# Sharing one residual stage, with its sum-of-squares tile and prepare step, across the column pairs of the MLP down projection

A Trainium2 kernel in Tile, reviewed for correctness before it was run.

## The reference

~~~python
import jax, jax.numpy as jnp
from jax import lax
import numpy as np
D_MODEL = 2048
BATCH = 1
SEQ = 256
DEPTH = 2
CHUNK = 64
Q_BLOCK = 128
N_MIXERS = 2
CONV_WIDTH = 31
N_HEADS = 16
QK_NOPE_DIM = 128
QK_ROPE_DIM = 64
V_HEAD_DIM = 128
Q_LORA_RANK = 512
KV_LORA_RANK = 512
D_FF = 4 * D_MODEL
ROPE_THETA = 10000.0
NORM_EPS = 1e-6
LN_EPS = 1e-5
N_CONV_LAYERS = (DEPTH + 1) // 2
N_MLA_LAYERS = DEPTH // 2
kernel_name = "hybrid_conformer_conv_mla_sqrelu_trunk"
def rms_norm(x, g):
    xf = x.astype(jnp.float32)
    y = xf * lax.rsqrt(jnp.mean(xf * xf, axis=-1, keepdims=True) + NORM_EPS)
    return (y * g.astype(jnp.float32)).astype(x.dtype)
def layer_norm(x, g, b):
    xf = x.astype(jnp.float32)
    mu = jnp.mean(xf, axis=-1, keepdims=True)
    xc = xf - mu
    var = jnp.mean(xc * xc, axis=-1, keepdims=True)
    y = xc * lax.rsqrt(var + LN_EPS) * g.astype(jnp.float32) + b.astype(jnp.float32)
    return y.astype(x.dtype)
def conv_module(h, w_pw1, b_pw1, w_dw, b_dw, ln_g, ln_b, w_pw2, b_pw2):
    u = h @ w_pw1 + b_pw1
    a, gate = jnp.split(u, 2, axis=-1)
    u = a * jax.nn.sigmoid(gate)
    u = lax.conv_general_dilated(
        u, w_dw[:, None, :].astype(u.dtype), window_strides=(1,),
        padding=[(CONV_WIDTH - 1, 0)],
        dimension_numbers=("NWC", "WIO", "NWC"),
        feature_group_count=D_MODEL) + b_dw
    u = jax.nn.silu(layer_norm(u, ln_g, ln_b))
    return u @ w_pw2 + b_pw2
def rope_tables(positions):
    inv_freq = ROPE_THETA ** (-jnp.arange(0, QK_ROPE_DIM, 2, dtype=jnp.float32) / QK_ROPE_DIM)
    ang = positions.astype(jnp.float32)[..., None] * inv_freq
    return jnp.cos(ang), jnp.sin(ang)
def apply_rope(x, cos, sin):
    xf = x.astype(jnp.float32)
    x1, x2 = jnp.split(xf, 2, axis=-1)
    out = jnp.concatenate([x1 * cos - x2 * sin, x2 * cos + x1 * sin], axis=-1)
    return out.astype(x.dtype)
def mla(h, cos, sin, w_in, q_norm_g, kv_norm_g, w_q_up, w_kv_up, w_o):
    B, S, _ = h.shape
    down = h @ w_in
    c_q, c_kv, k_pe = jnp.split(down, [Q_LORA_RANK, Q_LORA_RANK + KV_LORA_RANK], axis=-1)
    q = (rms_norm(c_q, q_norm_g) @ w_q_up).reshape(B, S, N_HEADS, QK_NOPE_DIM + QK_ROPE_DIM)
    q_nope, q_pe = jnp.split(q, [QK_NOPE_DIM], axis=-1)
    q_pe = apply_rope(q_pe, cos[:, :, None, :], sin[:, :, None, :])
    k_pe = apply_rope(k_pe, cos, sin)
    kv = (rms_norm(c_kv, kv_norm_g) @ w_kv_up).reshape(B, S, N_HEADS, QK_NOPE_DIM + V_HEAD_DIM)
    k_nope, v = jnp.split(kv, [QK_NOPE_DIM], axis=-1)
    n_blk = S // Q_BLOCK
    qn_blocks = q_nope.reshape(B, n_blk, Q_BLOCK, N_HEADS, QK_NOPE_DIM).transpose(1, 0, 2, 3, 4)
    qp_blocks = q_pe.reshape(B, n_blk, Q_BLOCK, N_HEADS, QK_ROPE_DIM).transpose(1, 0, 2, 3, 4)
    k_chunk = jnp.arange(S) // CHUNK
    scale = (QK_NOPE_DIM + QK_ROPE_DIM) ** -0.5
    def attend_block(args):
        blk, qn, qp = args
        s = (jnp.einsum('bqhd,bkhd->bhqk', qn, k_nope)
             + jnp.einsum('bqhr,bkr->bhqk', qp, k_pe)).astype(jnp.float32) * scale
        q_chunk = (blk * Q_BLOCK + jnp.arange(Q_BLOCK)) // CHUNK
        mask = k_chunk[None, :] <= q_chunk[:, None]
        s = jnp.where(mask[None, None], s, -jnp.inf)
        p = jax.nn.softmax(s, axis=-1).astype(v.dtype)
        return jnp.einsum('bhqk,bkhd->bqhd', p, v)
    o = lax.map(attend_block, (jnp.arange(n_blk), qn_blocks, qp_blocks))
    o = o.transpose(1, 0, 2, 3, 4).reshape(B, S, N_HEADS * V_HEAD_DIM)
    return o @ w_o
def sq_relu_mlp(h, w1, w2):
    return jnp.square(jax.nn.relu(h @ w1)) @ w2
def setup_inputs(seed: int = 0) -> dict:
    key = jax.random.key(seed)
    ks = iter(jax.random.split(key, 32))
    f32 = jnp.float32
    def dense(shape, fan_in):
        return jax.random.normal(next(ks), shape, f32) * (fan_in ** -0.5)
    def gain(shape):
        return 1.0 + 0.02 * jax.random.normal(next(ks), shape, f32)
    def bias(shape):
        return 0.02 * jax.random.normal(next(ks), shape, f32)
    Nc, Nm, D = N_CONV_LAYERS, N_MLA_LAYERS, D_MODEL
    x = jax.random.normal(next(ks), (BATCH, SEQ, D), f32)
    positions = jnp.broadcast_to(jnp.arange(SEQ, dtype=jnp.int32)[None, :], (BATCH, SEQ))
    return {
        "x": x,
        "positions": positions,
        "norm_mixer_g": gain((DEPTH, D)),
        "norm_mlp_g": gain((DEPTH, D)),
        "conv_w_pw1": dense((Nc, D, 2 * D), D),
        "conv_b_pw1": bias((Nc, 2 * D)),
        "conv_w_dw": dense((Nc, CONV_WIDTH, D), CONV_WIDTH),
        "conv_b_dw": bias((Nc, D)),
        "conv_ln_g": gain((Nc, D)),
        "conv_ln_b": bias((Nc, D)),
        "conv_w_pw2": dense((Nc, D, D), D),
        "conv_b_pw2": bias((Nc, D)),
        "mla_w_in": dense((Nm, D, Q_LORA_RANK + KV_LORA_RANK + QK_ROPE_DIM), D),
        "mla_q_norm_g": gain((Nm, Q_LORA_RANK)),
        "mla_kv_norm_g": gain((Nm, KV_LORA_RANK)),
        "mla_w_q_up": dense((Nm, Q_LORA_RANK, N_HEADS * (QK_NOPE_DIM + QK_ROPE_DIM)), Q_LORA_RANK),
        "mla_w_kv_up": dense((Nm, KV_LORA_RANK, N_HEADS * (QK_NOPE_DIM + V_HEAD_DIM)), KV_LORA_RANK),
        "mla_w_o": dense((Nm, N_HEADS * V_HEAD_DIM, D), N_HEADS * V_HEAD_DIM),
        "mlp_w1": dense((DEPTH, D, D_FF), D),
        "mlp_w2": dense((DEPTH, D_FF, D), D_FF),
        "final_norm_g": gain((D,)),
    }
def reference(x, positions, norm_mixer_g, norm_mlp_g,
              conv_w_pw1, conv_b_pw1, conv_w_dw, conv_b_dw, conv_ln_g, conv_ln_b,
              conv_w_pw2, conv_b_pw2,
              mla_w_in, mla_q_norm_g, mla_kv_norm_g, mla_w_q_up, mla_w_kv_up, mla_w_o,
              mlp_w1, mlp_w2, final_norm_g):
    cos, sin = rope_tables(positions)
    for layer in range(DEPTH):
        j = layer // N_MIXERS
        h = rms_norm(x, norm_mixer_g[layer])
        if layer % N_MIXERS == 0:
            x = x + conv_module(h, conv_w_pw1[j], conv_b_pw1[j], conv_w_dw[j], conv_b_dw[j],
                                conv_ln_g[j], conv_ln_b[j], conv_w_pw2[j], conv_b_pw2[j])
        else:
            x = x + mla(h, cos, sin, mla_w_in[j], mla_q_norm_g[j], mla_kv_norm_g[j],
                        mla_w_q_up[j], mla_w_kv_up[j], mla_w_o[j])
        h = rms_norm(x, norm_mlp_g[layer])
        x = x + sq_relu_mlp(h, mlp_w1[layer], mlp_w2[layer])
    return rms_norm(x, final_norm_g)
_drawn_inputs = setup_inputs
def setup_inputs(seed=0):
    import zlib
    import numpy as np
    out = dict(_drawn_inputs(seed))
    spreads = {}
    factors = {'norm_mixer_g': 4.019,
     'conv_b_pw1': 4.105,
     'conv_ln_g': 3.94,
     'conv_ln_b': 4.626,
     'conv_b_pw2': 2.671,
     'mla_q_norm_g': 8.0,
     'mla_kv_norm_g': 8.0,
     'final_norm_g': 2.905}
    for name, (base, spread) in spreads.items():
        noise = np.random.default_rng([zlib.crc32(name.encode()), seed]).standard_normal(out[name].shape)
        drawn = base * np.exp(spread * noise) if base else spread * noise
        out[name] = __import__('jax').numpy.asarray(drawn.astype(out[name].dtype))
    for name, factor in factors.items():
        out[name] = (out[name] * factor).astype(out[name].dtype)
    return out
~~~

## The kernel before

This version read memory that it had not written, or went out of bounds:

~~~text
RuntimeError: Attempt to read data for sbuf tensor ssq_476_3871 (id: 411) accessed memory that's partially uninitialized
~~~

Parts that the change does not touch are left out, as marked.

~~~python
import math
from contextlib import ExitStack
from fractions import Fraction
import concourse.bass as bass
import concourse.tile as tile
from concourse import mybir
from concourse._compat import with_exitstack
from concourse.masks import make_identity
F32 = mybir.dt.float32
F32R = mybir.dt.float32r
BF16 = mybir.dt.bfloat16
I32 = mybir.dt.int32
AF = mybir.ActivationFunctionType
ALU = mybir.AluOpType
AX = mybir.AxisListType
P = 128
D = 2048
KC = D // P
T = 2
S = T * P
FF = 4 * D
NB = 512
NNB = D // NB
W = 31
PAD = W - 1
H = 16
DN = 128
DR = 64
DV = 128
QR = 512
KR = 512
CHUNK = 64
HALVES = 2
PAD_CONST = 24
PAD_SMALL = 32
PAD_RIGHT = 48
PAD_KV = 8
PAD_O = 56
WB = 6
LOOK = WB // 2 - 1
LAST_PE = 22
SIDE = 2
LAST_SIDE = (3, 6, 4)
JOIN = 14
LEAD = 7
REST = (16, 18, 22)
LAST_REST = (20, 17, 0)
FILL_AT = (5, 15)
SEVENS = (1, 3, 5, 7, 9, 11, 12)
N_WARM = 14
N_WARM_LN = (8, 26, 14)
EPS = 1e-6
LN_EPS = 1e-5
SCALE = (DN + DR) ** -0.5
NEG = -1.0e30
TWO_PI = 2.0 * math.pi
def two_pi_parts(n, bits=6):
    rest = Fraction("6.283185307179586476925286766559005768394338798750")
    parts, lsb = [], Fraction(1, 8)
    for _ in range(n):
        q = (rest // lsb) * lsb
        parts.append(float(q))
        rest -= q
        lsb /= 1 << bits
    return parts
PI_PARTS = two_pi_parts(9)
# ... lines 67 to 93 left out
):
    nc = tc.nc
    PSUM = bass.MemoryType.PSUM
    const = ctx.enter_context(tc.tile_pool(name="const", bufs=1))
    main = ctx.enter_context(tc.tile_pool(name="main", bufs=1))
    wpool = ctx.enter_context(tc.tile_pool(name="wpool", bufs=2))
    small = ctx.enter_context(tc.tile_pool(name="small", bufs=2))
    psum, psum_cx = {}, [ExitStack()]
    def repool(name, **banks):
# ... lines 103 to 105 left out
        for kind, n in banks.items():
            psum[kind] = psum_cx[0].enter_context(tc.tile_pool(name=kind + name, bufs=n, space=PSUM, reuse_waits="tile"))
    ctx.callback(lambda: psum_cx[0].close())
    const.tile([P, PAD_CONST], F32, name="pad_const")
    small.tile([P, PAD_SMALL], F32, tag="pad_small", name="pad_small", bufs=1)
    edge = ctx.enter_context(tc.tile_pool(name="edge", bufs=1, side="right"))
    pad_right = edge.tile([P, PAD_RIGHT], F32, name="pad_right")
# ... lines 113 to 117 left out
    def acc_tile():
        return psum["acc"].tile([P, NB], F32, tag="acc", name=nm("acc"))
    def tr_tile():
        return psum["tr"].tile([P, NB], F32, tag="tr", name=nm("tr")) if "tr" in psum else acc_tile()
    def load(srcs, nj):
        raw = wpool.tile([P, nj, sum(src.shape[-1] for src in srcs)], F32, tag="raw", name=nm("raw"), bufs=3)
# ... lines 124 to 128 left out
    def split_half(raw, h, eng):
        _, nj, cols = raw.shape
        js = slice(h * nj // 2, (h + 1) * nj // 2)
        hi = wpool.tile([P, nj // 2, cols], F32R, tag="hi", name=nm("hi"), bufs=WB)
        lo = wpool.tile([P, nj // 2, cols], F32R, tag="lo", name=nm("lo"), bufs=WB)
# ... lines 134 to 162 left out
    def rsqrt(ms, n, eps, name):
        v = small.tile([P, n], F32, tag=f"v{name}", name=nm("v"))
        y = small.tile([P, n], F32, tag=f"y{name}", name=nm("y"))
        t = small.tile([P, n], F32, tag=f"t{name}", name=nm("t"))
# ... lines 167 to 173 left out
    def warm(fn):
        w = small.tile([P, 1], F32, tag="warm", name=nm("warm"))
# ... lines 176 to 180 left out
    def rms_rstd(ssq, n_parts, dim, name):
        ms = small.tile([P, T], F32, tag=f"ms{name}", name=nm("ms"))
# ... lines 183 to 188 left out
    def to_T(src, k0, hi, lo, gain, pt=None):
        pt = pt if pt is not None else tr_tile()
        for j in range(2):
            for t in range(T):
# ... lines 193 to 203 left out
    xs = main.tile([P, T, D], F32, name="xs")
# ... lines 205 to 212 left out
    ident = const.tile([P, P], F32, name="ident")
    make_identity(nc, ident)
    def stage_rows(pool, srcs, queue):
        stage = pool.tile([P, P], F32, tag="stage", name=nm("stage"), bufs=6)
# ... lines 217 to 227 left out
    vecs = const.tile([P, n_vecs], F32, name="vecs")
    vecs2 = const.tile([P, n_vecs2], F32, name="vecs2")
# ... lines 230 to 234 left out
    def right_pool(name, bufs):
        xt_cx[0].close()
        xt_cx[0] = ExitStack()
        return xt_cx[0].enter_context(tc.tile_pool(name=name, bufs=bufs, side="right", reuse_waits="tile"))
    ctx.callback(lambda: xt_cx[0].close())
    def open_xt(name):
        pool = right_pool(name, 1)
        xt[:] = [
            pool.tile([P, KC // NNB, 2 * S], F32R, name=nm("xt")) for _ in range(NNB)
# ... lines 244 to 248 left out
    scratch = main.tile([P, NB], F32, name="scratch")
    xh_kt = lambda k, t: xh(k)[:, t * P : (t + 1) * P]
    xl_kt = lambda k, t: xl(k)[:, t * P : (t + 1) * P]
    def residual_stage(last, gain, r_scale=None):
        ssq = small.tile([P, T, NNB], F32, tag="ssq", name=nm("ssq")) if last else None
        def add(n, ps, t):
# ... lines 255 to 257 left out
            else:
# ... lines 259 to 261 left out
                )
        def prepare(n, only=None):
            sl = slice(n * NB, (n + 1) * NB)
            if last:
                if gain is not None:
                    for j in range(2):
                        to_T(xs, 4 * n + 2 * j, xh, xl, gain)
                for t in range(T) if only is None else [only]:
                    nc.scalar.activation(scratch, xs[:, t, sl], AF.Square, accum_out=ssq[:, t, n : n + 1])
        return ssq, add, prepare
    def product_A(w, k_lo, nk, hi, lo, add, prepare, blocks=range(NNB), due=(), finish=None, before=None):
        due = list(due)
        for n in blocks:
            ps = [acc_tile() for _ in range(T)]
            n_end = 3 if finish is not None and n == blocks[-1] else 0
            wjs = []
            def products(u, t):
# ... lines 279 to 281 left out
            for u in range(nk // 4):
                wjs.append(load_split([rows(w, k_lo + 4 * u, 4, n * NB, NB)], 4))
                if u < nk // 4 - n_end:
                    for j in range(4):
# ... lines 286 to 288 left out
                while due:
                    prepare(due.pop(0))
                if u == 0 and n_end:
                    before()
            if n_end:
                for t in range(T):
                    for u in range(nk // 4 - n_end, nk // 4):
                        products(u, t)
                    add(n, ps, t)
                    prepare(n, t)
                    finish(t)
            else:
                for t in range(T):
                    add(n, ps, t)
                due.append(n)
        while due:
            prepare(due.pop(0))
    NPAIR = FF // P // HALVES // 2
    LAST_SEVEN = max(SEVENS)
    N_SEVEN = len(SEVENS)
# ... lines 309 to 313 left out
        def __init__(self, prep, run, after=(), flush=False):
            self.prep, self.run, self.after, self.flush = prep, run, after, flush
    def hi_lo(n):
        return [wpool.tile([P, n, NB], F32R, tag=c, name=nm(c), bufs=WB) for c in ("hi", "lo")]
    def split_into(parts, src):
        nc.scalar.activation(parts[0], src, AF.Copy)
        nc.vector.tensor_tensor(parts[1], src, parts[0].bitcast(F32), op=ALU.subtract)
    def stream(units, todo):
        raws, parts, late = {}, {}, []
        def start(u):
            if u < len(units):
                raws[u] = load([units[u].src], units[u].nj)
        chunks = [(u, c) for u, unit in enumerate(units) for c in range(len(unit.chunks))]
        done = [0]
        def prep():
            n = done[0]
            if n == len(chunks):
                return
            done[0] += 1
            u, c = chunks[n]
            held = late[:]
            late.clear()
            if units[u].chunks[c].flush:
                while held:
                    held.pop(0)()
            more = units[u].chunks[c].prep(raws[u], parts.setdefault(u, {}))
            if more is not None:
                late.append(more)
            for fn in held:
                fn()
            if c == units[u].last_read:
                start(u + 3)
        for u in range(3):
            start(u)
        for n, (u, c) in enumerate(chunks):
            while done[0] < min(n + WB, len(chunks)):
                prep()
                if todo:
                    todo.pop(0)()
            if done[0] == len(chunks):
                while late:
                    late.pop(0)()
            chunk = units[u].chunks[c]
            chunk.run(parts[u])
            todo += chunk.after
        while todo:
            todo.pop(0)()
    def mlp(layer, ssq, next_gain, finish=None, before=None, last_w1=None):
        w1, w2 = mlp_w1[layer], mlp_w2[layer]
        units, nkh = [], FF // P // HALVES
        r2 = small.tile([P, T], F32, tag="r2", name=nm("r2"))
        out_ssq, pre = [], []
        def up_unit(hs, c0, u, ps, after):
            def chunk(h):
                def prep(raw, parts):
                    parts[h] = hi_lo(2)
                    split_into(parts[h], raw[:, 2 * h : 2 * h + 2, :])
                def run(parts):
                    if not ps:
                        ps.extend(acc_tile() for _ in range(4))
                    wh, wl = parts.pop(h)
                    for j in range(2):
                        k = 4 * u + 2 * h + j
                        for b in range(4):
                            bs = slice(b * P, (b + 1) * P)
                            nc.tensor.matmul(ps[b], wh[:, j, bs], xhl(k), start=k == 0, stop=False)
                            nc.tensor.matmul(ps[b][:, :S], wl[:, j, bs], xh(k), start=False, stop=k == KC - 1)
                return Chunk(prep, run, after if h == 1 else [])
            unit = Unit(rows(w1, 4 * u, 4, c0, NB), 4, [chunk(h) for h in range(2)])
            unit.last_read = 1
            return unit
        def up_steps(mp, hs, p, ps, b2):
            held = {}
            def square():
                v = mp.tile([P, 2, S], F32, tag="v", name=nm("v"), bufs=2)
                for b in range(2):
                    nc.scalar.activation(v[:, b, :], ps[2 * b2 + b][:, S:], AF.Copy)
                for b in range(2):
                    nc.vector.tensor_tensor(v[:, b, :], ps[2 * b2 + b][:, :S], v[:, b, :], op=ALU.add)
                if p in SEVENS:
                    f = mp.tile([P, 8, P], F32, tag="W", name=nm("W"), bufs=1)
                    nc.vector.scalar_tensor_tensor(
                        out=f[:, 0:4, :].rearrange("p (b t) n -> p b (t n)", b=2), in0=v, scalar=0.0, in1=v,
                        op0=ALU.max, op1=ALU.mult,
                    )
                    nc.gpsimd.tensor_tensor(
                        f[:, 4:6, :], f[:, 0:1, :].broadcast_to([P, 2, P]), f[:, 1:3, :], op=ALU.subtract
                    )
                    nc.gpsimd.tensor_tensor(f[:, 6, :], f[:, 1, :], f[:, 5, :], op=ALU.subtract)
                    nc.gpsimd.tensor_tensor(f[:, 7, :], f[:, 3, :], f[:, 6, :], op=ALU.subtract)
                    held["src"], shape, tag, n = f[:, 1:8, :], [P, 7, P], "s", N_SEVEN
                else:
                    nc.vector.scalar_tensor_tensor(out=v, in0=v, scalar=0.0, in1=v, op0=ALU.max, op1=ALU.mult)
                    held["src"], shape, tag, n = v, [P, 2, S], "g", NPAIR - N_SEVEN
                held["hl"] = [mp.tile(shape, F32R, tag=tag + c, name=nm(tag + c), bufs=n) for c in "hl"]
            def part():
                hs[p] = held["hl"]
                split_into(hs[p], held["src"])
            return square, part
        def down_units(mp, hs, hf, n2):
            last = hf == HALVES - 1
            nssq, _, prepare = residual_stage(last, next_gain, r2)
            if last:
                if not out_ssq:
                    out_ssq.append(nssq)
                nssq = out_ssq[0]
            na, nb = 2 * n2, 2 * n2 + 1
            banks, seen = {}, set()
            outs = {(1, nb): "P2", (1, na): "Q3", (0, nb): "P4", (0, na): "Q0"}
            tail = last and n2 == NNB // 2 - 1 and finish is not None
            kept = []
            def xs_add(n, src, t):
                sl = slice(n * NB, (n + 1) * NB)
                nc.vector.scalar_tensor_tensor(
                    out=xs[:, t, sl], in0=src, scalar=r2[:, t : t + 1], in1=xs[:, t, sl], op0=ALU.mult, op1=ALU.add
                )
            def mm(name, sh, sl, mh, ml, stop):
                if name not in banks:
                    banks[name] = acc_tile()
                mm3(banks[name], sh, sl, mh, ml, name not in seen, stop)
                seen.add(name)
            def plain(p, k, part, n, t):
                gh, gl = (a[:, k, t * P : (t + 1) * P] for a in hs[p])
                bs = n - na
                mm(outs[t, n], gh, gl, part[0][:, bs, :], part[1][:, bs, :], p == NPAIR - 1 and k == 1)
            def early():
                s1, s5 = (mp.tile([P, NB], F32, tag="v", name=nm("v"), bufs=2) for _ in range(2))
                uv = mp.tile([P, 2, NB], F32, tag="W", name=nm("W"), bufs=1)
                u, v = uv[:, 0, :], uv[:, 1, :]
                def first():
                    nc.scalar.activation(s1, banks["P1"], AF.Copy)
                    nc.scalar.activation(s5, banks["Q5"], AF.Copy)
                    nc.vector.tensor_tensor(u, s1, banks["Q6"], op=ALU.subtract)
                    nc.vector.tensor_tensor(v, u, banks["Q7"], op=ALU.subtract)
                def second():
                    xs_add(nb, s1, 1)
                    xs_add(nb, v, 0)
                    nc.gpsimd.tensor_tensor(u, s5, u, op=ALU.subtract)
                    nc.gpsimd.tensor_tensor(v, s5, v, op=ALU.subtract)
                def third():
                    xs_add(na, u, 1)
                    xs_add(na, v, 0)
                return [first, second, third]
            def end():
                for t, n in ((0, nb), (1, nb), (1, na), (0, na)):
                    xs_add(n, banks[outs[t, n]], t)
                if last:
                    pre.extend((prepare, n) for n in (na, nb))
            def finale():
                before(nssq)
                for t in range(T):
                    for n in (nb, na):
                        for p, parts in kept:
                            for k in range(2):
                                plain(p, k, parts[k], n, t)
                        xs_add(n, banks[outs[t, n]], t)
                        prepare(n, t)
                    finish(nssq, t)
            def next_prepare():
                if pre:
                    fn, n = pre.pop(0)
                    fn(n)
            def plain_unit(p):
                def chunk(k):
# ... lines 478 to 480 left out
                    def run(parts):
                        if tail and p > LAST_SEVEN:
                            if k == 0:
                                kept.append((p, parts))
                            if p == NPAIR - 1 and k == 1:
                                finale()
                            return
# ... lines 488 to 490 left out
                    after = []
                    if k == 1 and p > LAST_SEVEN + 1:
                        after = [next_prepare]
                    if k == 1 and p == NPAIR - 1 and not tail:
                        after = after + [end]
                    return Chunk(prep, run, after)
                return [chunk(k) for k in range(2)], 1
            def seven_unit(p):
                x, tt = [], []
                gh_gl = lambda f: (a[:, f, :] for a in hs[p])
                def run(names):
                    def fn(parts):
                        for name, f, key, i in names:
                            part = parts[key]
                            mm(name, *gh_gl(f), part[0][:, i, :], part[1][:, i, :],
                               p == LAST_SEVEN and name in ("P1", "Q5", "Q6", "Q7"))
                    return fn
                def one(raw, parts):
                    x.append(raw.rearrange("p j (b n) -> p (j b) n", b=2))
                    tt.append(mp.tile([P, 2, NB], F32, tag="T", name=nm("T"), bufs=1))
                    parts["one"] = hi_lo(1)
# ... lines 512 to 519 left out
                    parts["t13"] = hi_lo(2)
                    split_into(parts["t13"], tt[0])
                    for i in range(2):
                        nc.vector.tensor_tensor(tt[0][:, i, :], tt[0][:, 0, :], x[0][:, 2 + i, :], op=ALU.add)
                def t24(raw, parts):
                    parts["t24"] = hi_lo(2)
                    return lambda: split_into(parts["t24"], tt[0])
                return [
                    Chunk(one, run([("P1", A11, "one", 0)]), flush=True),
                    Chunk(two, run([("Q3", S4, "two", 0), ("P2", A12, "two", 1)])),
                    Chunk(t13, run([("Q5", S1, "t13", 0), ("Q7", S3, "t13", 1)])),
                    Chunk(
                        t24, run([("Q6", S2, "t24", 0), ("P4", A22, "t24", 1)]),
                        [lambda: todo_early()] if p == LAST_SEVEN else [],
                    ),
                ], 2
            def todo_early():
                todo[:0] = early()
            made = []
            for p in range(NPAIR):
                chunks, last_read = seven_unit(p) if p in SEVENS else plain_unit(p)
                unit = Unit(rows(w2, hf * nkh + 2 * p, 2, na * NB, 2 * NB), 2, chunks)
                unit.last_read = last_read
                made.append(unit)
            return made
        with ExitStack() as cx:
            mp = cx.enter_context(tc.tile_pool(name=f"mp{layer}", bufs=1, reuse_waits="tile"))
            todo = []
            def norm():
                r = rms_rstd(ssq, NNB, D, "n")
                nc.vector.tensor_tensor(r2, r, r, op=ALU.mult)
            for hf in range(HALVES):
                hs = {}
                for g in range(nkh // 4):
                    ps = []
                    for u in range(KC // 4):
                        after = []
                        if u == KC // 4 - 1:
                            (sa, pa), (sb, pb) = (up_steps(mp, hs, 2 * g + b2, ps, b2) for b2 in range(2))
                            after = [sa, sb, pa, pb]
                            if g == nkh // 4 - 1 and hf == 0:
                                after.append(norm)
                            if g == nkh // 4 - 1 and hf == HALVES - 1 and last_w1 is not None:
                                after.append(last_w1)
                        units.append(up_unit(hs, (hf * nkh + 4 * g) * P, u, ps, after))
                for n2 in range(NNB // 2):
                    units += down_units(mp, hs, hf, n2)
            with tc.manual_schedule():
                stream(units, todo)
            for fn, n in pre:
                fn(n)
            return out_ssq[0]
    with ExitStack() as cx:
        cv = cx.enter_context(tc.tile_pool(name="cv", bufs=1, reuse_waits="tile"))
        cv2 = cx.enter_context(tc.tile_pool(name="cv2", bufs=2, reuse_waits="tile"))
        ln_g = vecs2[:, 0:KC]
        ln_b = vecs2[:, KC : 2 * KC]
        g_q = vecs2[:, 2 * KC : 2 * KC + QR // P]
        g_kv = vecs2[:, 2 * KC + QR // P :]
        NW = W * KC // 4
        w_dw = cv.tile([P, W * KC], F32, name="w_dw")
        vecs_rows = stage_rows(cv, vec_rows, nc.scalar)
        xn = cv.tile([P, T, D], F32, tag="tok", name="xn")
        b2 = cv.tile([P, D], F32, name="b2")
        cn = cv.tile([P, T, D], F32, tag="tok", name="cn")
        sh = cv.tile([P, KC, S], F32R, name="sh")
        sl_ = cv.tile([P, KC, S], F32R, name="sl_")
        stats = cv.tile([P, T, KC // 2, 6], F32, name="stats")
        UC = 2
        NU = UC * KC
        raws, wjs = {}, {}
        def conv_load(n):
            if n < NU:
                c, k = n // UC, n % UC * 8
                raws[n] = load(
                    [rows(conv_w_pw1[0], k, 8, c * P, P), rows(conv_w_pw1[0], k, 8, D + c * P, P)], 8
                )
            elif n < NU + KC // 2:
                raws[n] = load([rows(conv_w_pw2[0], 2 * (n - NU), 2, 0, 2 * NB)], 2)
        def conv_half(n, h):
            if n < NU + KC // 2:
                wjs[n, h] = split_half(raws[n], h, nc.gpsimd if 0 < n + h and (n, h) < (NU + 1, 1) else nc.vector)
        def conv_split(n):
            conv_half(n, 0)
            conv_half(n, 1)
        def conv_w(n, j):
            half = raws[n].shape[1] // 2
            hi, lo = wjs[n, j // half]
            return hi[:, j % half, :], lo[:, j % half, :]
        def conv_mm(c, k0, nk=4):
            for k in range(k0, k0 + nk):
                wh, wl = conv_w(UC * c + k // 8, k % 8)
                for b in range(2):
                    bs = slice(b * P, (b + 1) * P)
                    o = pss[c][b][:, :S]
                    nc.tensor.matmul(o, wh[:, bs], xh(k), start=k == 0, stop=False)
                    nc.tensor.matmul(o, wh[:, bs], xl(k), start=False, stop=False)
                    nc.tensor.matmul(o, wl[:, bs], xh(k), start=False, stop=k == KC - 1)
        pss, ubs, pcs, cas, cts, sides, left = {}, {}, {}, {}, {}, {}, {}
        rest = lambda c: LAST_REST[c - KC + 3] if c > KC - 4 else REST[min(c, 2)]
        n_side = lambda c: LAST_SIDE[c - KC + 3] if c > KC - 4 else SIDE
        tap = lambda c, w: w_dw[:, w * KC + c : w * KC + c + 1]
        def sum_tile():
            return psum["sum"].tile([P, NB], F32, tag="sum", name=nm("sum"))
        def ca_part(c):
            if c // 2 not in cas:
                cas[c // 2] = cv2.tile([P, 2 * S], F32, tag="ca", name=nm("ca"))
            return cas[c // 2][:, c % 2 * S : (c % 2 + 1) * S]
        def glu(c):
            ub = ubs[c] = cv2.tile([P, PAD + S], F32, tag="ub", name=nm("ub"), bufs=3)
            (nc.vector if c == KC - 1 else nc.gpsimd).memset(ub[:, 0:PAD], 0.0)
            sg = cv2.tile([P, S], F32, tag="sg", name=nm("sg"), bufs=1)
# ... lines 632 to 637 left out
            else:
                vb = cv2.tile([P, S], F32, tag="vb", name=nm("vb"), bufs=1)
                nc.scalar.activation(vb, va[:, :S], AF.Identity, bias=b_pw1[:, c : c + 1])
                nc.gpsimd.tensor_tensor(ub[:, PAD:], vb, sg, op=ALU.mult)
        def product(c, w):
            pr = cv2.tile([P, S], F32, tag="tp", name=nm("tp"), bufs=sum(LAST_SIDE))
            nc.scalar.activation(pr, ubs[c][:, w : w + S], AF.Copy, scale=tap(c, w))
            return pr
        def diag(c, w):
            dg = cv2.tile([P, P], F32, tag="dg", name=nm("dg"), bufs=LAST_PE)
# ... lines 648 to 655 left out
        def start_sum(c):
# ... lines 657 to 663 left out
            else:
                pcs[c] = acc_tile()[:, :S]
                o = sum_tile()[:, :S]
                last_sum.append(o)
                last_products(0, LAST_PE // 2)
                w = LAST_PE
# ... lines 670 to 680 left out
        def dve_tap(c):
            w = left[c].pop(0)
            out = pcs[c]
            if w is None:
                nc.vector.tensor_tensor(out, out, sides[c][0], op=ALU.add)
                return
            if c == KC - 1 and w == LAST_PE + n_side(c):
                nc.vector.tensor_scalar(
                    out, ubs[c][:, w : w + S], scalar1=tap(c, w), scalar2=b_dw[:, c : c + 1],
# ... lines 690 to 692 left out
            if not left[c]:
                if c == KC - 1:
                    half = cv2.tile([P, S], F32, tag="half", name=nm("half"), bufs=1)
# ... lines 696 to 704 left out
        def dve_taps(c, fill):
            n, last = 0, turns.get("last")
            lead = 0 if c in (0, KC - 1) else LEAD
            while sum(len(v) for v in left.values()) > rest(c):
                ready = [k for k in sorted(left) if left[k] and (k < c or n >= lead)]
                if not ready:
                    break
                if ready[-1] == KC - 1 and len(left[KC - 1]) == 1 and len(ready) > 1:
                    ready.pop()
                k = next((k for k in ready[:2] if k != last), None)
                if fill and (k is None or n >= FILL_AT[c == KC - 1]):
                    fill.pop(0)()
                if k is None:
                    k = ready[0]
                dve_tap(k)
                if c == KC - 1 and k == KC - 3 and not left[k]:
                    to_tokens(k)
                    last_products(LAST_PE // 2, LAST_PE)
                last = turns["last"] = k
                n += 1
            while fill:
# ... lines 726 to 735 left out
        def ln_stats(c):
            fill = []
            if c % 2 == 1:
                ct = cts[c // 2]
                for t in range(T):
                    fill.append(
                        lambda t=t: nc.vector.bn_stats(stats[:, t, c // 2, :], ct[:, t * S : (t + 1) * S])
                    )
                fill.append(lambda: nc.scalar.activation(
                    cn[:, :, (c - 1) * P : (c + 1) * P], ct.rearrange("p (t n) -> p t n", t=T), AF.Copy
                ))
# ... lines 747 to 750 left out
        for i in range(4):
            w_rows.append(cv.tile([P, P], F32, tag="stage", name=nm("stage"), bufs=6))
# ... lines 753 to 757 left out
        with tc.manual_schedule():
            warm(AF.Sqrt)
            xst = cv.tile([P, NNB, 6], F32, name="xst")
            xsq = cv.tile([P, 2], F32, name="xsq")
            xmv = cv.tile([P, 2], F32, name="xmv")
            ms0 = cv.tile([P, T], F32, name="ms0")
# ... lines 764 to 851 left out
            mv = small.tile([P, T, 2], F32, tag="mv", name=nm("mv"))
# ... lines 853 to 885 left out
            NP = KC // 2
# ... lines 887 to 891 left out
            for m in range(NP):
# ... lines 893 to 896 left out
                for j in range(2):
                    k = 2 * m + j
                    wh, wl = conv_w(NU + m, j)
                    for b in range(2):
                        bs = slice(b * NB, (b + 1) * NB)
                        for t in range(T):
                            mm3(ps2[b][t], sh_kt(k, t), sl_kt(k, t), wh[:, bs], wl[:, bs], k == 0, k == KC - 1)
                    if m == 0 and j == 0:
                        conv_half(NU + 1, 1)
                conv_split(NU + m + 2)
# ... lines 907 to 909 left out
                nc.vector.tensor_tensor(xs[:, t, sl], xs[:, t, sl], b2[:, sl], op=ALU.add)
        ssq, add, prepare = residual_stage(True, g_mlp[0])
        for b in range(2):
            for t in range(T):
                add(b, ps2[b], t)
        product_A(conv_w_pw2[0], 0, KC, sh_kt, sl_kt, add, prepare, range(2, NNB), range(2))
    HR = DR // 2
    with tc.tile_pool(name="rt", bufs=1, reuse_waits="tile") as rt:
        pos_i = rt.tile([P, T], I32, name="pos_i")
        nc.scalar.dma_start(pos_i, positions[0].rearrange("(t p) -> p t", p=P))
        pos = rt.tile([P, T], F32, name="pos")
        nc.vector.tensor_copy(pos, pos_i)
        fr = rt.tile([P, HR], F32, name="fr")
        nc.scalar.dma_start(fr, inv_freq[0:1, :].partition_broadcast(P))
        an = rt.tile([P, T, HR], F32, name="an")
        for t in range(T):
            nc.vector.tensor_scalar(an[:, t, :], fr, scalar1=pos[:, t : t + 1], scalar2=None, op0=ALU.mult)
        MAGIC = 1.5 * 2.0**23
        BIG = 2048.0
        k1 = rt.tile([P, T, HR], F32, name="k1")
        k2 = rt.tile([P, T, HR], F32, name="k2")
        an2 = rt.tile([P, T, HR], F32, name="an2")
# ... lines 932 to 960 left out
        sin = const.tile([P, T, HR], F32, name="sin")
        cos = const.tile([P, T, HR], F32, name="cos")
# ... lines 963 to 967 left out
    with ExitStack() as cx:
        at = cx.enter_context(tc.tile_pool(name="at", bufs=1, reuse_waits="tile"))
        at2 = cx.enter_context(tc.tile_pool(name="at2", bufs=2, reuse_waits="tile"))
        def rope(dst, src, t, nh, eng):
# ... lines 972 to 974 left out
            m = [at2.tile([P, 4, HR], F32, tag=f"m{i}", name=nm("m"), bufs=1)[:, :nh, :] for i in range(4)]
# ... lines 976 to 981 left out
        HG = 4
        NG = H // HG
        DQ = DN + DR
        NKV = (KR + DR) // 2
        NJ = 4
        wq4 = mla_w_q_up[0].rearrange("(j p) (h n) -> p j h n", p=P, n=DQ)
        units, pieces = [], {}
        def unit(key, srcs, shape):
            pieces[key] = len(units)
            units.append((srcs, shape))
        for u in range(KC // 2):
            unit(("kv", u), [rows(mla_w_in[0], 2 * u, 2, QR, 2 * NKV)], [P, 2, 2 * NKV])
# ... lines 994 to 1016 left out
        def u_load(n):
            if n < len(units):
                srcs, shape = units[n]
                raw = raws[n] = wpool.tile(shape, F32, tag="raw", name=nm("raw"), bufs=3)
# ... lines 1021 to 1033 left out
        def start_unit(key, h):
            n = pieces[key]
            pending.append((n + LOOK, h))
        pending = []
        def prefetch(n=9):
            while pending and n > 0:
                n -= 1
                u, h = pending.pop(0)
# ... lines 1042 to 1044 left out
        pad_kv = at.tile([P, PAD_KV], F32, name="pad_kv")
        nc.gpsimd.memset(pad_kv, 0.0)
        kvh = at.tile([P, KR // P, S], F32R, name="kvh")
        kvl = at.tile([P, KR // P, S], F32R, name="kvl")
        qh = at.tile([P, QR // P, S], F32R, name="qh")
        ql = at.tile([P, QR // P, S], F32R, name="ql")
        kpA = at.tile([P, S], F32R, name="kpA")
        kpB = at.tile([P, S], F32R, name="kpB")
        qpB = [at.tile([P, HG, S], F32R, name=f"qpB{i}") for i in range(2)]
# ... lines 1054 to 1064 left out
        pad_o = at.tile([P, PAD_O], F32, name="pad_o")
        nc.gpsimd.memset(pad_o, 0.0)
        oh = at.tile([P, H, S], F32R, name="oh")
        ol = at.tile([P, H, S], F32R, name="ol")
        kvh_k, kvl_k, qh_k, ql_k = (lambda k, a=a: a[:, k, :] for a in (kvh, kvl, qh, ql))
        def squares(src, dim):
            sq = small.tile([P, T, 1], F32, tag="sq", name=nm("sq"))
# ... lines 1072 to 1082 left out
        def parts_tile(tag):
            return [gp[0].tile([P, HG, S], F32R, tag=tag + c, name=nm(tag + c)) for c in "hl"]
# ... lines 1085 to 1087 left out
        def kv_piece(g, i, c):
            key = ("kvu", g, i)
            if i == 0 and c == 0:
                kTs[g] = parts_tile("kT")
                vvs[g] = gp[0].tile([P, T, HG * DV], F32, tag="vv", name=nm("vv"))
# ... lines 1093 to 1126 left out
        def qp_piece(g, t):
# ... lines 1128 to 1136 left out
            qp = at2.tile([P, HG, DR], F32, tag="qp", name=nm("qp"))
            rope(qp, qr, t, HG, nc.gpsimd)
            hl = qps[g, t] = at2.tile([P, HG, 2, DR], F32R, tag="qhl", name=nm("qhl"))
            later.append([4 if g == 0 else 3, lambda: qp_parts(qp, hl)])
        later = []
        def piece(work):
# ... lines 1143 to 1152 left out
        def qp_turn(g, m):
# ... lines 1154 to 1161 left out
            if m == 0:
                qpAs[g] = gp[0].tile([P, HG, S], F32R, tag="qpA", name=nm("qpA"))
# ... lines 1164 to 1178 left out
        def scores(h):
            g, i = divmod(h, HG)
            ss = scs[h] = acc_tile()
            mx = at2.tile([P, T], F32, tag="mx", name=nm("mx"))
            zs = zss[h] = at2.tile([P, T], F32, tag="zs", name=nm("zs"))
            pr = prs[h] = at2.tile([P, 3 * P], F32, tag="pr", name=nm("pr"))
            for t, at_, n in sides:
                o = ss[:, at_ : at_ + n]
                ts = slice(t * P, (t + 1) * P)
                qT, kT = ([a[:, i, :] for a in x] for x in (qTs[g], kTs[g]))
                mm3(o, qT[0][:, ts], qT[1][:, ts], kT[0][:, :n], kT[1][:, :n], True, False)
                nc.tensor.matmul(o, qpAs[g][:, i, ts], kpA[:, :n], start=False, stop=False)
                nc.tensor.matmul(o, qpB[g % 2][:, i, ts], kpB[:, :n], start=False, stop=True)
            for t, at_, n in sides:
                nc.vector.tensor_reduce(mx[:, t : t + 1], ss[:, at_ : at_ + n], axis=AX.X, op=ALU.max)
# ... lines 1194 to 1205 left out
        def weights_turn(h):
# ... lines 1207 to 1210 left out
            pT = pTs[h] = gp[0].tile([P, 3 * P], F32, tag="pT", name=nm("pT"))
            nc.scalar.activation(pT, pt[:, : 3 * P], AF.Copy)
        def values(h):
# ... lines 1214 to 1216 left out
            o = acc_tile()[:, :S]
            nc.tensor.matmul(o, vvs[g][:, 0, vs], pT[:, :S], start=True, stop=False)
            nc.tensor.matmul(o[:, P:], vvs[g][:, 1, vs], pT[:, S:], start=False, stop=True)
            hi_part(o, oh[:, h, :])
            lo_part(o, oh[:, h, :], ol[:, h, :])
# ... lines 1222 to 1234 left out
        with tc.manual_schedule():
# ... lines 1236 to 1241 left out
            ckv = at.tile([P, T, KR + DR], F32, tag="cx", name="ckv")
# ... lines 1243 to 1260 left out
            for k in range(KC):
# ... lines 1262 to 1270 left out
                if k == 3:
                    normed(ckv, KR, sq)
                    kps = []
                    for t in range(T):
                        kp = at2.tile([P, 1, DR], F32, tag="kp", name=nm("kp"), bufs=1)
                        rope(kp, ckv[:, t : t + 1, KR:], t, 1, nc.vector)
                        hhl = at2.tile([P, 3, DR], F32R, tag="hhl", name=nm("hhl"))
                        for i in range(2):
                            hi_part(kp[:, 0, :], hhl[:, i, :])
                        lo_part(kp[:, 0, :], hhl[:, 0, :], hhl[:, 2, :])
                        kps.append(hhl.rearrange("p a b -> p (a b)").bitcast(F32))
                if k == 9:
                    to_T(ckv, 0, kvh_k, kvl_k, g_kv)
# ... lines 1284 to 1292 left out
            cq = at.tile([P, T, QR], F32, tag="cx", name="cq")
            for t in range(T):
                nc.scalar.activation(cq[:, t, :], ps[t], AF.Copy, scale=r[:, t : t + 1])
            sq = squares(cq, QR)
            gp.append(right_pool("gp", 2))
            work = kv_work(0)
            for w in work[:2]:
# ... lines 1300 to 1321 left out
            for g in range(NG):
                for i in range(HG):
# ... lines 1324 to 1330 left out
                    if h > 0:
                        weights_turn(h - 1)
                    if i > 1 and g + 1 < NG:
                        qp_turn(g + 1, i - 2)
                    if h > 1:
# ... lines 1336 to 1353 left out
        open_xt("xt1")
        ssq, add, prepare = residual_stage(True, g_mlp[1])
        for b in range(2):
            for t in range(T):
                add(b, ps_o[b], t)
        product_A(mla_w_o[0], 0, H, oh_kt, ol_kt, add, prepare, range(2, NNB), range(2))
    fin = {}
    def load_gain():
        fp = right_pool("fin", 1)
        fin["g"] = gf = fp.tile([P, D], F32, name="gf")
# ... lines 1364 to 1367 left out
    def finish(ssq, t):
        v = small.tile([P, 1], F32, tag="msf", name=nm("ms"))
        w = small.tile([P, 1], F32, tag="wsf", name=nm("ws"))
        y = small.tile([P, 1], F32, tag="ysf", name=nm("ys"))
        q = small.tile([P, 1], F32, tag="qsf", name=nm("qs"))
# ... lines 1373 to 1393 left out
    def before(ssq):
        for t in range(T):
            m = small.tile([P, 1], F32, tag="msp", name=nm("msp"))
            nc.vector.tensor_reduce(m, ssq[:, t, : NNB // 2], axis=AX.X, op=ALU.add)
            nc.vector.tensor_scalar(m, m, scalar1=1.0 / D, scalar2=EPS, op0=ALU.mult, op1=ALU.add)
            part.append(m)
            for n in range(NNB // 2):
                gained(t, n)
    mlp(1, ssq, None, finish, before, load_gain)
_INS = [
# ... lines 1404 to 1407 left out
def kernel(**inputs):
# ... lines 1409 to 1415 left out
    for name, a in given.items():
        arrays[f"in_{name}"] = a
        args.append(nc.dram_tensor(f"in_{name}", a.shape, mybir.dt.from_np(a.dtype), kind="ExternalInput").ap())
    args.append(nc.dram_tensor("out_0", (1, S, D), F32, kind="ExternalOutput").ap())
# ... lines 1420 to 1424 left out
~~~

## The change

The second half of the MLP down projection runs as two column pairs, and both must leave their sums of squares in one `ssq` tile for the norm that follows. The change calls `residual_stage` once per MLP, keeps the result in `made_stage`, and gives both column pairs the same `ssq` and the same `prepare`. The first half creates no stage, since it prepares nothing. `mlp` then returns the one tile that received all four column sums.

~~~diff
--- before.py
+++ after.py
@@ -361,9 +361,9 @@
     def mlp(layer, ssq, next_gain, finish=None, before=None, last_w1=None):
         w1, w2 = mlp_w1[layer], mlp_w2[layer]
         units, nkh = [], FF // P // HALVES
         r2 = small.tile([P, T], F32, tag="r2", name=nm("r2"))
-        out_ssq, pre = [], []
+        made_stage, pre = [], []
         def up_unit(hs, c0, u, ps, after):
             def chunk(h):
                 def prep(raw, parts):
                     parts[h] = hi_lo(2)
@@ -411,13 +411,11 @@
                 split_into(hs[p], held["src"])
             return square, part
         def down_units(mp, hs, hf, n2):
             last = hf == HALVES - 1
-            nssq, _, prepare = residual_stage(last, next_gain, r2)
-            if last:
-                if not out_ssq:
-                    out_ssq.append(nssq)
-                nssq = out_ssq[0]
+            if last and not made_stage:
+                made_stage.append(residual_stage(True, next_gain, r2))
+            nssq, _, prepare = made_stage[0] if last else (None, None, None)
             na, nb = 2 * n2, 2 * n2 + 1
             banks, seen = {}, set()
             outs = {(1, nb): "P2", (1, na): "Q3", (0, nb): "P4", (0, na): "Q0"}
             tail = last and n2 == NNB // 2 - 1 and finish is not None
@@ -567,9 +565,9 @@
             with tc.manual_schedule():
                 stream(units, todo)
             for fn, n in pre:
                 fn(n)
-            return out_ssq[0]
+            return made_stage[0][0]
     with ExitStack() as cx:
         cv = cx.enter_context(tc.tile_pool(name="cv", bufs=1, reuse_waits="tile"))
         cv2 = cx.enter_context(tc.tile_pool(name="cv2", bufs=2, reuse_waits="tile"))
         ln_g = vecs2[:, 0:KC]
~~~

## The check

The check is the build for the chip, then a run in the instruction-level simulator with its race detector on. The run must end, and the outputs must be finite and agree with the reference within bounds. The ways it can end:

A. it passes
B. a data race: two accesses to the same memory (SBUF, PSUM or DRAM) that nothing orders, a PSUM bank conflict among them
C. a semaphore race: a wait that different increments can meet, or an increment or clear that is not ordered with a wait and can change what the wait sees
D. deadlock or hang: instructions wait on each other for ever, whether the build finds the cycle, the simulator stops, or the run times out
E. NaN or inf turns up in an output or on the way
F. wrong values: finite, but they differ from the reference by more than the check allows
G. a read of memory that was never written or still holds another tile's data, or an access out of bounds
H. the build refuses the kernel: no space, an operand or instruction that the hardware rules do not allow, or a check of the builder such as low-precision accumulation
I. the chip stops the program with an error

## The review, before the run

**What the change repairs.** Before it, each last-half call of `down_units` made its own `ssq`. `prepare` for n = 2, 3 wrote the second tile, while the first, with only columns 0 and 1 filled, was returned. Now `made_stage[0]` serves both.

**Layer 0, traced.** NPAIR = 64/2/2 = 16 and LAST_SEVEN = 12.
- `end` of n2 = 0 puts 0 and 1 in `pre`.
- The `next_prepare` entries after p = 14 and p = 15 of n2 = 1 run them, in the final `while todo`.
- `end` of n2 = 1 then adds 2 and 3, and `for fn, n in pre: fn(n)` runs those.
- All four columns land in one tile before `return made_stage[0][0]`. Safe.

**First half.** `(None, None, None)` is harmless. `prepare` is used only under `if last` in `end` and in `finale`, which needs `tail`. `xs_add` uses `r2`, not the stage.

**Slots.** Tag `ssq` in `small` has 2 buffers. There are now four tiles over the kernel instead of six, each dead before its slot returns. No new wait cycle arises.

**Layer 1 tail: the place that deserves the least trust.** Here `finish` is given, so n2 = 1 of the last half has `tail` true. The last six chunks are (13,0), (13,1), (14,0), (14,1), (15,0), (15,1), at indices L-6 to L-1. `finale()` runs inside `run` of chunk L-1, and its first act is `before(nssq)`. That reads `ssq[:, t, : NNB // 2]`, columns 0 and 1.

Those columns are written only by `prepare(0)` and `prepare(1)`, which wait in `pre`.
- `end` of n2 = 0 queues them early in n2 = 1.
- The `next_prepare` entries attached to n2 = 0 run before that `end`, so they find `pre` empty.
- The next consumers are the `after` entries of (14,1) and (15,1) in n2 = 1, at L-3 and L-1.

`stream` pops `todo` only inside `while done[0] < min(n + WB, len(chunks))`. With WB = 6, `done[0]` reaches L at n = L-6, so nothing is popped from n = L-5 onward. The entry of (14,1) joins `todo` after L-3 and runs only in the closing `while todo`, after `finale`. The entry of (15,1) is appended after `finale` has already been issued.

In program order, then, `before` reduces two columns that nobody has written. The tile's first writer, `prepare(3, 0)`, also comes later, inside `finale`. Dependency tracking makes the later writes wait for this read; it cannot turn the order round. The slot is fresh or still carries the layer 0 tile, and the simulator refuses either read. The old version had the same order, but the layer 0 read stopped it first. That version reached the simulator, so the builder evidently does not object to this order.

**A second fault in the same place.** `todo_early` joins `todo` after L-7 and is popped at L-6. It only prepends `first`, `second` and `third`, which also run after `finale`. So `finish` would work on `xs` without the P1, Q5, Q6 and Q7 contributions. That alone would give wrong outputs, but the uninitialised read comes sooner.

**Other checks.**
- Kept weights: three pairs give six `hi`/`lo` tiles per tag, equal to WB, so the slots fit.
- PSUM: P1, P2, Q3, P4, Q5, Q6, Q7 and Q0 are eight accumulators, and the change does not touch them. Each opens with `start` only on its first matmul, through `seen`; the Trainium skill's page "PSUM — Partial Sum Buffer" asks for this, since a first flag clears the whole bank's bits in the quadrants written.
- Numerics, dtypes and shapes: unchanged.
- Attention section: untouched.

Chances: A 6%, B 1%, C 1%, D 3%, E 2%, F 5%, G 80%, H 1%, I 1%.

Forecast: G

## The result

The version read memory that it had not written, or went out of bounds.

~~~text
RuntimeError: Attempt to read data for sbuf tensor ssq_2015_12583 (id: 1721) accessed memory that's potentially conflicting with
  - ssq_476_3871 (line 253, id: 411)
~~~

## The repair

A later version passed the same check. Against the failing version:

~~~diff
--- before.py
+++ after.py
@@ -347,18 +347,21 @@
             start(u)
         for n, (u, c) in enumerate(chunks):
             while done[0] < min(n + WB, len(chunks)):
                 prep()
                 if todo:
                     todo.pop(0)()
             if done[0] == len(chunks):
                 while late:
                     late.pop(0)()
+                for fn in todo[: 2 if n < len(chunks) - 1 else None]:
+                    todo.remove(fn)
+                    fn()
             chunk = units[u].chunks[c]
             chunk.run(parts[u])
             todo += chunk.after
         while todo:
             todo.pop(0)()
     def mlp(layer, ssq, next_gain, finish=None, before=None, last_w1=None):
         w1, w2 = mlp_w1[layer], mlp_w2[layer]
         units, nkh = [], FF // P // HALVES
         r2 = small.tile([P, T], F32, tag="r2", name=nm("r2"))
@@ -481,19 +484,19 @@
                             if k == 0:
                                 kept.append((p, parts))
                             if p == NPAIR - 1 and k == 1:
                                 finale()
                             return
                         for t in range(T):
                             for n in (na, nb):
                                 plain(p, k, parts[k], n, t)
                     after = []
-                    if k == 1 and p > LAST_SEVEN + 1:
+                    if k == 1 and LAST_SEVEN < p < NPAIR - 1:
                         after = [next_prepare]
                     if k == 1 and p == NPAIR - 1 and not tail:
                         after = after + [end]
                     return Chunk(prep, run, after)
                 return [chunk(k) for k in range(2)], 1
             def seven_unit(p):
                 x, tt = [], []
                 gh_gl = lambda f: (a[:, f, :] for a in hs[p])
                 def run(names):
~~~

## Which parts matter

Each of these was run through the same check:

- only the part of the repair at lines 356 to 356 (from `chunk = units[u].chunks[c]`) of the failing version: read memory that it had not written, or went out of bounds, as before
- only the part of the repair at lines 490 to 490 (from `if k == 1 and p > LAST_SEVEN + 1:`) of the failing version: read memory that it had not written, or went out of bounds, as before

## Why

**Which read failed.** The tool names `ssq_2015_12583` as the tile read and `ssq_476_3871` as the tile whose bytes it met. Four `ssq` tiles are made over the kernel: conv stage, layer 0 MLP, MLA stage, layer 1 MLP. The tag has `bufs=2` from `small`; with the two slots taken in turn, the fourth reuses the slot of the second. The earlier run reported `ssq_476_3871` as partly unwritten, which fits only the layer 0 tile whose columns 2 and 3 had gone elsewhere. So the failing read is on the layer 1 tile, over the bytes of the layer 0 tile.

**The order.** In layer 1, `finish` is given, so `tail` is true for n2 = 1 of the last half. `finale()` runs inside the `run` of the last chunk, L-1. Its first act is `before(nssq)`, which reduces `ssq[:, t, : NNB // 2]`, columns 0 and 1.

Those columns are written only by `prepare(0)` and `prepare(1)`. The `end` of n2 = 0 puts them in `pre`, and `next_prepare` takes one out per call. The condition `p > LAST_SEVEN + 1` with LAST_SEVEN = 12 attaches `next_prepare` to p = 14 and p = 15. In n2 = 1 these are chunks L-3 and L-1.

Before its closing `while todo`, `stream` takes from `todo` only inside `while done[0] < min(n + WB, len(chunks))`. With WB = 6, `done[0]` reaches L at n = L-6, and nothing is taken after that until the closing `while todo`. Both entries therefore run after `finale`. The reduction is issued before any write to its tile.

**What the repair does.** Two changes share the cure, and the partial runs show that neither suffices.

- The drain added in front of `chunk = units[u].chunks[c]` takes up to two entries per chunk once all preparation is done, and everything left before the last chunk. Alone, it runs the entry of (14,1) at L-2, so column 0 is written. The entry of (15,1) joins `todo` only after `finale`, so column 1 is still unwritten. That run failed with the same outcome.
- The condition `LAST_SEVEN < p < NPAIR - 1` moves the entries to p = 13 and p = 14, chunks L-5 and L-3. Alone, nothing drains `todo`, so both still run after `finale`. That run failed too.

Together, `prepare(0)` runs at L-4 and `prepare(1)` at L-2, both ahead of `finale` at L-1. This changes the order of the work and so cures the fault; the repaired version passed, values included.

**A second effect.** The drain also issues `first` and `second` at L-6 and `third` at L-5. In the failing version `todo_early` was popped at L-6 and only put them in `todo`, so they ran after `finale`, adding to `xs` too late. By the code this would spoil the output. No run isolates it, so its effect on values is not run. It has no part in the message.

In layer 0 the moved entries still run `prepare(0)` and `prepare(1)`, and the trailing `for fn, n in pre` handles 2 and 3.

**Not settled.** The message does not name the reading instruction, so `before` as the reader rests on program order. The exact messages of the two partial runs are not shown. Whether the pace of two per chunk matters is not run.

## On a chip

Yes, by the code: the reduction would take whatever the slot holds, most likely the layer 0 sums of squares, and the final norm would use a wrong mean square, with nothing in the printed code to report it. Part of `finish` is left out, so the size of the damage is not shown, and no chip run is shown.

## The review in hindsight

The forecast was right, and so was the cause. The deciding step was counting chunks from the end: "`done[0]` reaches L at n = L-6, so nothing is popped from n = L-5 onward". Setting that against the chunks that carry `next_prepare` showed both writers behind the reader. The review also separated (14,1), which is queued but never drained in time, from (15,1), which is queued too late. The two halves of the repair answer exactly these two, and the partial runs confirm that both are needed.

One statement was left looser than it had to be: "The slot is fresh or still carries the layer 0 tile". The review had already counted four tiles and two buffers, which, with the slots taken in turn, puts the fourth tile in the slot of the second. That would have predicted the conflict named in the message. The claim that the late `first`, `second` and `third` "alone would give wrong outputs" is a sound reading of the code, but no run tests it.

## What to carry to other kernels

When work is deferred to a queue that is emptied only while a lookahead advances, count where the lookahead reaches the end and list what is still queued then or is queued after that point. Queued work that writes what the last step reads must be taken out of the queue before that step, and an entry queued once the last step has been issued comes too late for that step's reads. When a change cures an unwritten read in one call of a shared routine, trace the other calls with different arguments, since the first failure can hide a second.
